# A change to a kernel

A Trainium2 kernel in raw Bass. Each change is traced through the code before it is run; then its result is given, and at the end why.

## The inputs

From the reference program:

~~~python
D_MODEL = 1024
BATCH = 1
SEQ = 1024
DEPTH = 2
DEC_BATCH = 8
DEC_SEQ = 8
PAST_LEN = 2048
PAGE_SIZE = 128
N_A = DEPTH // 2
N_B = DEPTH - N_A
D_RNN = D_MODEL
N_LRU_BLOCKS = 4
LRU_BW = D_RNN // N_LRU_BLOCKS
CONV_W = 4
C_GATE = 8.0
N_HEADS = 16
N_KV_HEADS = 4
HEAD_DIM = 64
GROUP = N_HEADS // N_KV_HEADS
WINDOW = 128
ATTN_BLOCK = WINDOW
N_BUCKETS = 32
MAX_DISTANCE = 128
D_FF = 3 * D_MODEL
FFN_CONV_W = 3
EPS = 1e-6
NEG_INF = -1e30
kernel_name = "yoco_rglru_swa_sink_convffn_step"
~~~

The reference program's inputs, by name, type and shape:

~~~text
x_prompt: float32 [1, 1024, 1024]
x_sample: float32 [8, 8, 1024]
state_lru_h: float32 [1, 8, 1024]
state_lru_conv: float32 [1, 8, 3, 1024]
state_ffn_conv: float32 [2, 8, 2, 3072]
cache_k_win: float32 [8, 128, 4, 64]
cache_v_win: float32 [8, 128, 4, 64]
a_norm: float32 [1, 1024]
a_w_in: float32 [1, 1024, 2048]
a_conv_w: float32 [1, 4, 1024]
a_conv_b: float32 [1, 1024]
a_gate_r_w: float32 [1, 4, 256, 256]
a_gate_r_b: float32 [1, 1024]
a_gate_i_w: float32 [1, 4, 256, 256]
a_gate_i_b: float32 [1, 1024]
a_lambda: float32 [1, 1024]
a_w_out: float32 [1, 1024, 1024]
kv_norm: float32 [1024]
w_kv: float32 [1024, 512]
b_kv: float32 [512]
k_norm: float32 [64]
b_norm: float32 [1, 1024]
w_q: float32 [1, 1024, 1024]
b_q: float32 [1, 1024]
q_norm: float32 [1, 64]
sinks: float32 [1, 16]
w_o: float32 [1, 1024, 1024]
b_o: float32 [1, 1024]
rel_bias: float32 [32, 16]
f_norm: float32 [2, 1024]
f_w_up: float32 [2, 1024, 6144]
f_conv_w: float32 [2, 3, 3072]
f_conv_b: float32 [2, 3072]
f_w_down: float32 [2, 3072, 1024]
~~~

## The kernel

This version passes the check below. Parts that the changes do not touch are left out, as marked.

~~~python
from contextlib import ExitStack
import numpy as np
import concourse.bass as bass
from concourse import mybir
P = 128
F32 = mybir.dt.float32
F32R = mybir.dt.float32r
ACT = mybir.ActivationFunctionType
ALU = mybir.AluOpType
AX_X = mybir.AxisListType.X
ds = bass.ds
D = 1024
SEQ = 1024
DEC_B = 8
DEC_T = 8
NS = DEC_B * DEC_T
T = SEQ + NS
KD = D // P
LRU_BLOCKS = 4
# ... lines 20 to 23 left out
HEADS = 16
KV_HEADS = 4
HD = 64
WIN = 128
NB = SEQ // WIN
LS = WIN + DEC_T
BUCKETS = 32
# ... lines 31 to 35 left out
FB = 6
NFB = FT // FB
FV = 384
# ... lines 39 to 42 left out
N_Q = N_KV + 2
N_O = N_Q + KD // 2
N_F1 = N_O + KD // 2
N_END = N_F1 + NFB * (FB + KD // 2)
(C_ANORM, C_CONVW, C_CONVB, C_RB, C_IB, C_LAM, C_KVN, C_BN, C_FN, C_BO, C_BQ, C_BKV, C_SCONV, C_SH) = \
    (0, 1, 5, 6, 7, 8, 9, 10, 11, 13, 14, 15, 16, 40)
NPROW = 48
N_PRM, N_FRM = 18, 10
NPB = 3
LROW = 36
NFROW = 40
F_W, F_B, F_S = 0, 3, 4
class Tally:
    def __init__(self, eng, sem):
        self.eng, self.sem, self.at = eng, sem, 0
    def mark(self, ins):
        ins.then_inc(self.sem, 1)
        self.at = self.at + 1
    def settle(self):
        self.eng.wait_ge(self.sem, self.at)
def wait(eng, sem, value):
    if not isinstance(value, int) or value > 0:
        eng.wait_ge(sem, value)
def build(nc, A):
    with ExitStack() as ctx:
        def sem(name):
            return ctx.enter_context(nc.semaphore(name))
# ... lines 70 to 79 left out
        nhi = take("nhi", [P, KD, T], F32R)
        nlo = take("nlo", [P, KD, T], F32R)
# ... lines 82 to 93 left out
        lstash = pcol[:, :, C_SCONV:C_SCONV + LROW]
# ... lines 95 to 111 left out
        xrows = at("xrows", [P, 9, D], F32, reg_h)
        prow = xrows[NS:NS + NPROW, 8, :]
# ... lines 114 to 133 left out
        ps = ctx.enter_context(nc.psum_tensor("ps", [P, 8, 512], F32))
        raw_ready = [sem(f"raw_ready{s}") for s in range(2)]
        hi_ready = [sem(f"hi_ready{s}") for s in range(2)]
# ... lines 137 to 143 stand in the diff
        sq_dve = sem("sq_dve")
        tr_ready = sem("tr_ready")
        tr_act = sem("tr_act")
        tr_dve = sem("tr_dve")
        dve_seq = sem("dve_seq")
        pool_seq = sem("pool_seq")
        sq_done = sem("sq_done")
        sq_added = sem("sq_added")
# ... lines 152 to 170 left out
        scan_done = sem("scan_done")
        hlast_done = sem("hlast_done")
# ... lines 173 to 178 stand in the diff
        win_out = sem("win_out")
        y_out = sem("y_out")
# ... lines 181 to 210 left out
        strip_dram = nc.dram_tensor("strip", [HEADS * P * FV], F32, kind="Internal").ap()
# ... lines 212 to 214 left out
        def chunk(c):
            return ds(CHUNKS[c][0], CHUNKS[c][1])
# ... lines 217 to 221 left out
        def gate_tiles(c, m):
            if m == 0:
                return t1[:, :], t2[:, :]
            if isinstance(c, int) and c == LRU_BLOCKS - 1:
                return tlast[:, 0, :], tlast[:, 1, :]
            return tuple(z[:, ds(2 * c + 2 + i, 1), :].rearrange("p o t -> p (o t)") for i in range(2))
        def requests(ap):
            return ap.rearrange("p (b t) -> p b t", b=DEC_B)
# ... lines 230 to 243 stand in the diff
                return (ps[:, bank_no, 0:4 * NPROW].rearrange("p (k c) -> p k c", k=4), pcol[:, 4 * h:4 * h + 4, 0:NPROW])
            if job[0] == "f":
# ... lines 246 to 248 left out
            _, tt, h = job
# ... lines 250 to 254 left out
        n_set_act, n_set_dve = (NSET + 1) // 2, NSET // 2
# ... lines 256 to 259 left out
        def end_out(m):
            tt, h = ends[m]
# ... lines 262 to 278 left out
        def prep_jobs():
            jobs = []
            for m in range(4):
                outs = []
                for q in range(4):
                    blk, a = 2 * m + q // 2, q % 2
                    src = (t1, t2)[a]
# ... lines 286 to 297 left out
                jobs.append((outs, ps[:, (6 + m) % 8, :], kct[:, m // 2, 512 * (m % 2):512 * (m % 2) + 512]))
            return jobs
# ... lines 300 to 314 stand in the diff
                    eng.wait_ge(rows_in[0], 16)
                wait(eng, lo_ready[s], n)
                eng.dma_start(raw[s][:, 0:cols].rearrange("p (k n) -> p k n", n=P), src).then_inc(raw_ready[s], 16)
# ... lines 318 to 323 left out
            def lru_loads(c):
# ... lines 325 to 327 left out
                    load(4 * c + 1, s, w_cols(w_in, c * 256 + s * P), KD * P)
# ... lines 329 to 338 stand in the diff
                for r, src in ((0, A["f_conv_w"][layer]), (3, A["f_conv_b"][layer:layer + 1, :]),
                               (4, A["state_ffn_conv"][layer].rearrange("b w d -> (b w) d"))):
                    eng.dma_start(frow[o + r:o + r + src.shape[0], :], src).then_inc(frm_in, 16)
                    count += 1
            with nc.allow_non_contiguous_dma(reason="64 single elements each"):
                for e in range(2):
                    for i, name in enumerate(("q_norm", "k_norm")):
                        src = A[name][0, :] if name == "q_norm" else A[name]
# ... lines 347 to 351 left out
            with nc.allow_non_contiguous_dma(reason="a few single elements"):
                eng.dma_start(sinkb[:, :], bass.AP(A["sinks"].tensor, 0, [[0, P], [1, HEADS]])).then_inc(sink_in, 16)
                for r in range(4):
                    for j in range(4):
                        p0 = 32 * r + DEC_T * j
                        src = bass.AP(A["sinks"].tensor, j, [[0, DEC_T], [4, KV_HEADS], [1, 1]])
# ... lines 358 to 364 left out
            def ffn(layer, n0):
                up, down = A["f_w_up"][layer], A["f_w_down"][layer]
                with eng.Fori(0, NFB) as b:
# ... lines 368 to 370 left out
                    with eng.Fori(0, KD // 2) as i:
                        for s in range(2):
                            src = down.rearrange("(k p) n -> p k n", p=P)[:, ds(b * FB, FB), ds(i * 256 + s * P, P)]
# ... lines 374 to 379 left out
            for t in range(KD):
                a, j, n, s = t // 4, t % 4, N_Q + t // 2, t % 2
                eng.wait_ge(lo_ready[s], n)
                for e in range(2):
                    dst = raw[s][:, :].rearrange("p (k e d) -> p k e d", k=KD, e=2)[:, :, e, :]
                    eng.dma_start(dst, wq[:, :, a, e, j, :]).then_inc(raw_ready[s], 16)
            def attention_data():
# ... lines 387 to 390 left out
                for g in range(KV_HEADS):
                    src = bass.AP(strip_dram.tensor, WIN - 1 + 4 * g * P * FV, [[FV - 1, P], [P * FV, 4], [1, 2 * WIN]])
                    eng.dma_start(bias[:, 4 * g:4 * g + 4, :], src).then_inc(bias_in[g], 16)
                    if g == 0:
                        eng.dma_start(cv[:, :, :], cache["v"]).then_inc(cv_in, 16)
                        for r in range(4):
                            for j in range(4):
                                src = bass.AP(strip_dram.tensor, WIN - 1 + j * P * FV,
# ... lines 399 to 415 left out
            for t in range(KD):
# ... lines 417 to 420 left out
                for e in range(2):
                    for a in range(2):
                        dst = raw[s][HD * e:HD * e + HD, a * 512:a * 512 + 512].rearrange("p (j n) -> p j n", j=4)
                        eng.dma_start(dst, wo[:, a, e, :, t * P:(t + 1) * P]).then_inc(raw_ready[s], 16)
            ffn(1, N_F1)
            for g in range(3):
                eng.wait_ge(tr_dve, TR_DVE_END[g])
                eng.wait_ge(tr_act, TR_ACT_END[g])
                if g < 2:
                    dst = A["y_prompt"][0, 384 * g:384 * g + 384, :].rearrange("(i p) d -> p i d", p=P)
                    eng.dma_start(dst, yrows[:, 3 * g:3 * g + 3, :]).then_inc(y_out, 16)
                else:
                    dst = A["y_prompt"][0, 768:1024, :].rearrange("(i p) d -> p i d", p=P)
                    eng.dma_start(dst, yrows[:, 6:8, :]).then_inc(y_out, 16)
# ... lines 435 to 447 left out
        def _(pe):
            pe.wait_ge(const_ready, 4)
            def set_up(first, end):
                for m in range(first, end):
                    job, bk = setup[m], SET_BANK[m]
                    before_m = [i for i in range(m) if SET_BANK[i] == bk]
                    if before_m:
                        pe.wait_ge(tr_act if before_m[-1] % 2 == 0 else tr_dve, before_m[-1] // 2 + 1)
                    if job[0] == "p":
                        pe.wait_ge(prm_in, 16 * N_PRM)
                        for i in range(4):
                            k = 4 * job[1] + i
                            last = pe.transpose(ps[:, bk, i * NPROW:(i + 1) * NPROW], prow[:, k * P:(k + 1) * P],
                                                ident[NS:NS + NPROW, NS:NS + NPROW])
                    elif job[0] == "f":
                        pe.wait_ge(frm_in, 16 * N_FRM)
                        for i in range(12):
                            k = 12 * job[1] + i
                            last = pe.transpose(ps[:, bk, i * NFROW:(i + 1) * NFROW], frow[:, k * P:(k + 1) * P],
                                                ident[0:NFROW, 0:NFROW])
# ... lines 468 to 474 stand in the diff
                                                ident[0:w, 0:w])
                    last.then_inc(tr_ready, 1)
            def piece(n, s, c, nk, mhi, mlo, before=None):
                wait(pe, bank_free[3 * s + c], n)
                out = bank(3 * s + c, c)
                for k in range(nk):
                    if before:
                        before(c, k)
                    w = ds(k * P, P)
                    pe.matmul(out, whi[s][:, w], mhi[:, k, chunk(c)], start=(k == 0), stop=False)
                    pe.matmul(out, whi[s][:, w], mlo[:, k, chunk(c)], start=False, stop=False)
                    last = pe.matmul(out, wlo[s][:, w], mhi[:, k, chunk(c)], start=False, stop=(k == nk - 1))
                last.then_inc(bank_ready[3 * s + c], 1)
            def unit(n, s, nk, mhi, mlo, before=None, stats_of=None):
                pe.wait_ge(hi_ready[s], n + 1)
                pe.wait_ge(lo_ready[s], n + 1)
                def stats_between(c, k):
                    if (c, k) == (1, nk - 2):
                        stats(stats_of, 0)
                for c in range(3):
# ... lines 495 to 501 stand in the diff
                if c == 2:
                    pe.wait_ge(stat_sqrt, 3 * v + 1)
                out = bank(6 + c % 2, c)
                last = pe.matmul(out, ones[:, :], t2[:, chunk(c)], start=True, stop=(v > 0))
                if v == 0:
# ... lines 507 to 538 stand in the diff
                else:
                    for s in range(2):
                        unit(4 * c, s, KD, nhi, nlo)
                for s in range(2):
                    unit(4 * c + 1, s, KD, nhi, nlo)
                pe.wait_ge(xc_lo, 2 * c + 2)
                for m in range(2):
                    for s in range(2):
                        unit(4 * c + 2 + m, s, 2, xchi, xclo)
# ... lines 548 to 550 left out
            def z_split(base_count):
                def before(c, k):
                    pe.wait_ge(z_lo, base_count + k + 1)
                return before
            for ks in (range(KD - 2), range(KD - 2, KD)):
                for s in range(2):
                    if ks[0] == 0:
                        pe.wait_ge(hi_ready[s], N_OUT + 1)
                        pe.wait_ge(lo_ready[s], N_OUT + 1)
                    for c in range(3):
# ... lines 561 to 567 stand in the diff
                            last = pe.matmul(out, wlo[s][:, w], nhi[:, k, chunk(c)], start=False, stop=(k == KD - 1))
                        if ks[0] > 0:
                            last.then_inc(bank_ready[3 * s + c], 1)
            with pe.Fori(1, KD // 2 - 1) as i:
# ... lines 572 to 599 left out
            def state_job(layer, m):
                if m == 0:
                    pe.wait_ge(stash_done, KD + (layer + 1) * FT)
                    if layer == 0:
                        pe.wait_ge(hlast_done, KD)
# ... lines 605 to 610 left out
            def head_stat(i, c):
# ... lines 612 to 614 left out
                src = ksq if i == 1 else y
# ... lines 616 to 755 left out
                transposes(i)
            values(NSTEP - 1)
# ... lines 758 to 764 stand in the diff
                    unit(N_O + i, s, KD, nhi, nlo)
            for s in range(2):
                unit(N_F1 - 1, s, KD, nhi, nlo, stats_of=3 if s == 1 else None)
# ... lines 768 to 773 left out
            for m, (tt, h) in enumerate(ends):
                if m >= 8:
                    pe.wait_ge(tr_act if m % 2 == 0 else tr_dve,
                               (n_set_act if m % 2 == 0 else n_set_dve) + (m - 8) // 2 + 1)
                w = P if tt < 8 else NS
                for i in range(4):
                    last = pe.transpose(ps[0:w, m % 8, i * P:(i + 1) * P], x[:, 4 * h + i, tt * P:tt * P + w],
                                        ident[:, :])
# ... lines 782 to 806 stand in the diff
                    view, dst = job_out(setup[m], SET_BANK[m])
                    act.activation(dst, view, ACT.Copy).then_inc(tr_act, 1)
            def prep(n, s, cols, phase=""):
                act.wait_ge(raw_ready[s], raw_count_at(n, phase))
                wait(act, bank_ready[3 * s + 2], n)
# ... lines 812 to 815 left out
            def square(v, k, c):
                act.wait_ge(sq_added, sq_base(v) + 3 * k + c - 2)
                act.activation(t1[:, chunk(c)], x[:, k, chunk(c)], ACT.Square).then_inc(sq_done, 1)
            def root(v, c):
                act.wait_ge(stat_ready, 3 * v + c + 1)
                act.activation(rstd[:, chunk(c)], bank(6 + c % 2, c), ACT.Sqrt, bias=epst[:, 0:1])\
                   .then_inc(stat_sqrt, 1)
            def norm_hi(u, v, chunks, between=None):
                for c in chunks:
                    w = CHUNKS[c][1]
                    for k in range(KD):
                        act.wait_ge(xn_mult, 24 * u + 8 * c + k + 1)
# ... lines 828 to 840 stand in the diff
            set_up(0, SET_END[0])
            squares_in(0)
            set_up(SET_END[0], SET_END[1])
            root(0, 0)
# ... lines 845 to 855 stand in the diff
                gp, gs = sp_view(convin, hist)
                wait(act, conv_done, convs)
                wait(act, stash_done, stashes)
# ... lines 859 to 866 left out
            def lru_block(c, last):
                for s in range(2):
                    n, kt = 4 * c, 2 * c + s
                    evac_conv(s, n, 3, 2 * kt, kt)
# ... lines 871 to 877 stand in the diff
                        b = 3 * s + ch
                        act.wait_ge(bank_ready[b], n + 1)
                        apart()
                        act.activation(z[:, ds(2 * c + s, 1), chunk(ch)], bank(b, ch).rearrange("p (o t) -> p o t", o=1),
                                       ACT.Gelu_apprx_tanh).then_inc(bank_free[b], 1)
                        if ch == 1:
                            prep(n + 1, s, 2 * P)
                if last:
                    act.wait_ge(bank_ready[5], 4 * c + 2)
# ... lines 887 to 893 stand in the diff
                        for ch in range(3):
                            b = 3 * s + ch
                            apart()
                            act.wait_ge(bank_ready[b], n + 1)
                            act.activation(t[:, chunk(ch)], bank(b, ch), ACT.Sigmoid,
                                           bias=pcol[:, ds(kt, 1), col]).then_inc(bank_free[b], 1)
                            if ch == 1:
                                prep(n + 1, s, 2 * P if m == 0 else KD * P)
                for m in range(2):
                    n, kt = 4 * c + 2 + m, 2 * c + m
                    t = gate_tiles(c, m)[0]
                    act.wait_ge(bank_free[2], n + 1)
                    apart()
                    act.activation(rstd[:, :], t, ACT.Tanh, scale=sp[:, 0, ds(kt, 1)]).then_inc(tanh_done, 1)
                    apart()
                    act.wait_ge(tanh_done, kt + 1)
                    act.activation(t, t, ACT.Exp, scale=sp[:, 1, ds(kt, 1)]).then_inc(a_ready, 1)
                    act.wait_ge(one_a2, kt + 1)
                    act.activation(y[:, :], y[:, :], ACT.Sqrt).then_inc(root_ready, 1)
# ... lines 913 to 916 left out
            for k in range(KD - 2, KD):
                act.wait_ge(z_ready, k + 1)
                act.activation(nhi[:, k, :], z[:, k, :], ACT.Copy).then_inc(z_hi, 1)
            def residual(n, i, v, last_cols, phase, last=False, u=None):
                for s in range(2):
                    for c in range(3):
# ... lines 923 to 927 left out
                        act.wait_ge(sq_added, sq_base(v) + 6 * i + 3 * s + c - 2)
                        apart()
                        act.activation(t1[:, chunk(c)].rearrange("p (o t) -> p o t", o=1),
                                       x[:, ds(2 * i + s, 1), chunk(c)], ACT.Square).then_inc(sq_done, 1)
# ... lines 932 to 971 left out
            def state_copy(layer, m):
                _, view, dst = state_jobs(layer)[m]
# ... lines 974 to 994 left out
            def kv_out(m, s, c):
                b = 3 * s + c
                dst = kf[:, s, chunk(c)] if m == 0 else (t1, t2)[s][:, chunk(c)]
# ... lines 998 to 1044 left out
            def prep_out(ms):
                for m in ms:
                    if m % 2 == 0:
                        _, view, dst = jobs[m]
# ... lines 1049 to 1111 left out
            for m in range(len(ends)):
                if m % 2 == 0:
                    act.wait_ge(tr_ready, NSET + m + 1)
                    view, dst = end_out(m)
# ... lines 1116 to 1118 left out
        def _(dve):
# ... lines 1120 to 1126 left out
            def set_up(first, end):
                for m in range(first + 1, end, 2):
                    dve.wait_ge(tr_ready, m + 1)
                    view, dst = job_out(setup[m], SET_BANK[m])
                    dve.tensor_copy(dst, view).then_inc(tr_dve, 1)
# ... lines 1132 to 1135 left out
            def recip(v, c):
                dve.wait_ge(stat_sqrt, 3 * v + c + 1)
                seq.mark(dve.reciprocal(rstd[:, chunk(c)], rstd[:, chunk(c)]))
            def norm(u, gain, v, chunks, between=None):
                order = [(c, k) for c in chunks for k in range(KD)]
                for j in range(len(order) + 1):
                    i = 8 * order[0][0] + j
                    if j < len(order):
                        c, k = order[j]
                        if k == 0 and v is not None:
                            seq.settle()
                        if i >= 2:
                            dve.wait_ge(xn_lo, 24 * u + i - 1)
                        dve.scalar_tensor_tensor(y[:, ds((k % 2) * 384, CHUNKS[c][1])], x[:, k, chunk(c)],
                                                 pcol[:, k, gain:gain + 1], rstd[:, chunk(c)], ALU.mult, ALU.mult)\
                           .then_inc(xn_mult, 1)
                    if j >= 1:
                        c, k = order[j - 1]
                        dve.wait_ge(xn_mult, 24 * u + i)
                        dve.wait_ge(xn_hi, 24 * u + i)
                        dve.tensor_tensor(nlo[:, k, chunk(c)], y[:, ds((k % 2) * 384, CHUNKS[c][1])],
# ... lines 1157 to 1163 stand in the diff
                dve.wait_ge(tr_dve, SET_END[c] // 2)
# ... lines 1165 to 1174 stand in the diff
                            seq.settle()
                        else:
                            ins.then_inc(sq_dve, 1)
            set_up(0, SET_END[0])
            squares_in(0)
            set_up(SET_END[0], SET_END[1])
            recip(0, 0)
            squares_in(1)
            prep(0, 0, KD * P)
            prep(0, 1, KD * P)
# ... lines 1185 to 1192 stand in the diff
            seq.mark(dve.tensor_scalar(spt[:, 2, :], lam, -1.0, 0.0, ALU.mult, ALU.max))
            seq.mark(dve.tensor_scalar(spt[:, 3, :], lam, 0.0, None, ALU.max))
            seq.settle()
            dve.tensor_tensor(spt[:, 0, :], spt[:, 2, :], spt[:, 3, :], ALU.add).then_inc(sp_ready, 1)
# ... lines 1197 to 1221 left out
            def conv(taps, hist, w, b, hists, free_banks, n, before):
# ... lines 1223 to 1228 left out
                for i in range(taps):
                    t = taps - 1 - i
                    for o, g, m in ((yp, gp[:, t:t + SEQ], "p"), (ys, gs[:, :, t:t + DEC_T], "s")):
                        if i == 0:
                            ins = dve.tensor_scalar(o, g, w(t), b, ALU.mult, ALU.add)
                        else:
                            ins = dve.scalar_tensor_tensor(o, g, w(t), o, ALU.mult, ALU.add)
# ... lines 1236 to 1240 left out
                        seq.settle()
            def lru_block(c, last, start):
# ... lines 1243 to 1251 stand in the diff
                    dve.tensor_tensor(xclo[:, s, :], y[:, :], xchi[:, s, :].bitcast(F32), ALU.subtract)\
# ... lines 1253 to 1263 stand in the diff
                for m in range(2):
# ... lines 1265 to 1272 stand in the diff
                    seq.mark(dve.tensor_tensor(tb, tb, y[:, :], ALU.mult))
                    seq.settle()
                    dve.wait_ge(a_ready, kt + 1)
                    seq.mark(dve.tensor_tensor(y[:, :], ta, ta, ALU.mult))
                    seq.settle()
                    dve.scalar_tensor_tensor(y[:, :], y[:, :], 1.0, rstd[:, :], ALU.add, ALU.mult).then_inc(one_a2, 1)
                    first1, first2 = (requests(t[:, SEQ:T])[:, :, 0] for t in (ta, tb))
                    h0 = pcol[:, ds(kt, 1), C_SH:C_SH + DEC_B].rearrange("p o b -> p (o b)")
                    seq.mark(dve.tensor_tensor(h0a[:, :], first1, h0, ALU.mult))
                    seq.settle()
                    seq.mark(dve.tensor_scalar(first1, first1, 0.0, None, ALU.mult))
                    dve.wait_ge(root_ready, kt + 1)
                    seq.mark(dve.tensor_tensor(tb, tb, y[:, :], ALU.mult))
# ... lines 1286 to 1295 stand in the diff
            with dve.Fori(1, LRU_BLOCKS - 1) as c:
                lru_block(c, False, start + c * per)
            lru_block(LRU_BLOCKS - 1, True, start + (LRU_BLOCKS - 1) * per)
            assert seq.at == start + LRU_BLOCKS * per, (seq.at, start, per)
# ... lines 1300 to 1305 stand in the diff
                    for c in range(3):
                        if v is not None and s == 1 and c == 2:
                            recip(v, 0)
                            norm(u, gain, v, [0], lambda k: prep(n + 1, 1, next_cols) if k == 5 else None)
# ... lines 1310 to 1312 left out
                        if bias_col is None:
                            ins = dve.tensor_tensor(xt, bank(b, c), xt, ALU.add)
                        else:
                            ins = dve.scalar_tensor_tensor(xt, bank(b, c), pcol[:, ds(2 * i + s, 1), bias_col], xt,
# ... lines 1317 to 1393 left out
            for m in range(1, len(jobs), 2):
                if m == 7:
                    head_norm(2 + KD - 1, qz[:, KD - 1, :], 0)
                _, view, dst = jobs[m]
                dve.wait_ge(prep_tr, m + 1)
                dve.tensor_copy(dst, view).then_inc(prep_dve, 1)
            def before_exp(i):
# ... lines 1401 to 1417 left out
                else:
                    m = 2
                    w = pb[i % NPB][:, :, :].rearrange("p a b -> p (a b)")[:, 0:2 * LS].rearrange("p (h s) -> p h s", h=2)
                    for h in range(2):
                        ins = dve.scalar_tensor_tensor(w[:, h, :], ps[:, 2 * (i % 2), h * LS:(h + 1) * LS], SCALE,
# ... lines 1423 to 1445 left out
            def take_out(i):
# ... lines 1447 to 1449 left out
                src = ps[h0:h0 + HD, 6 + i % 2, :]
                if b < NB:
                    dst = qz[h0:h0 + HD, 4 * a:4 * a + 4, b * WIN:(b + 1) * WIN]
                    dve.tensor_copy(dst, src.rearrange("p (j q) -> p j q", j=4)).then_inc(o_copied, 1)
                else:
                    dst = qz[h0:h0 + HD, 4 * a:4 * a + 4, SEQ:T].rearrange("p j (r t) -> p j r t", r=DEC_B)
# ... lines 1456 to 1458 left out
            for a in range(2):
                src = qz[:, 4 * a:4 * a + 4, SEQ:T].rearrange("p j (r t) -> p r j t", r=DEC_B)
                dst = convin[:, 256 * a:256 * a + 256].rearrange("p (r j t) -> p r j t", r=DEC_B, j=4)
                dve.tensor_copy(dst, src).then_inc(qs_ready, 1)
# ... lines 1463 to 1471 left out
            for k in range(KD):
                dve.wait_ge(z_hi, KD + k + 1)
                dve.tensor_tensor(nlo[:, k, :], qz[:, k, :], nhi[:, k, :].bitcast(F32), ALU.subtract).then_inc(z_lo, 1)
# ... lines 1475 to 1479 left out
            for m in range(len(ends)):
                if m % 2 == 1:
                    dve.wait_ge(tr_ready, NSET + m + 1)
                    view, dst = end_out(m)
                    dve.tensor_copy(dst, view).then_inc(tr_dve, 1)
        @block.gpsimd
        def _(pool):
# ... lines 1487 to 1491 left out
            def sum_squares(v):
                for c in range(3):
                    seq.mark(pool.memset(t2[:, chunk(c)], 0.0))
                seq.settle()
                with pool.Fori(0, KD) as k:
                    for c in range(3):
                        pool.wait_ge(sq_done, sq_base(v) + 3 * k + c + 1)
# ... lines 1499 to 1506 stand in the diff
                    pool.tensor_copy(t2[:, chunk(c)], t).then_inc(sq_added, 1)
                else:
                    pool.wait_ge(sq_added, i)
                    pool.tensor_tensor(t2[:, chunk(c)], t2[:, chunk(c)], t, ALU.add).then_inc(sq_added, 1)
            pool.wait_ge(tr_act, n_set_act)
            pool.wait_ge(tr_dve, n_set_dve)
            def history(hist, src, convs, stashes):
                _, gs = sp_view(convin, hist)
                wait(pool, conv_done, convs)
                wait(pool, stash_done, stashes)
                pool.tensor_copy(gs[:, :, 0:hist], src.rearrange("p o (b w) -> p (o b) w", b=DEC_B))\
                    .then_inc(hist_ready, 1)
            def new_state(hist, dst_p, dst_s, b, n):
                gp, gs = sp_view(convin, hist)
                pool.wait_ge(bank_free[b], n + 1)
# ... lines 1522 to 1542 stand in the diff
                    g = base + f
                    history(2, fcol[:, ds(f, 1), 20 * layer + F_S:20 * layer + F_S + 16], 2 * (KD + g), KD + g)
                    _, gs = sp_view(convin, 2)
                    gp, _ = sp_view(convin, 2)
                    pool.wait_ge(conv_done, 2 * (KD + g) + 2)
                    pool.tensor_copy(fstash[:, ds(f, 1), 0:2], gp[:, SEQ:SEQ + 2].rearrange("p (o w) -> p o w", o=1))
# ... lines 1549 to 1554 stand in the diff
            pool.dma_start(strip_in_sb[0:BUCKETS, FV:FV + HEADS], A["rel_bias"]).then_inc(strip_in, 16)
            pool.dma_start(strip_in_sb[:, 0:FV], A["onehot"]).then_inc(strip_in, 16)
            for i in range(NSTEP):
# ... lines 1558 to 1565 left out
                pool.tensor_tensor(w, w, inv.broadcast_to([P, m, w.shape[2]]), ALU.mult).then_inc(p_ready, 1)
            pool.wait_ge(z_hi, KD + 1)
# ... lines 1568 to 1572 left out
def onehot_strip():
# ... lines 1574 to 1580 left out
    rows = np.zeros((BUCKETS + 1, FV), np.float32)
    rows[bucket[valid], np.arange(FV)[valid]] = 1.0
# ... lines 1583 to 1589 left out
def kernel(**inputs):
# ... lines 1591 to 1595 left out
    arrays, A = {}, {}
    for name, a in [*inputs.items(), ("onehot", onehot_strip())]:
        a = _np.ascontiguousarray(a)
        arrays[f"in_{name}"] = a
        A[name] = nc.dram_tensor(f"in_{name}", a.shape, _mybir.dt.from_np(a.dtype), kind="ExternalInput").ap()
    for name, shape in _OUTS:
        A[name] = nc.dram_tensor(f"out_{name}", shape, _mybir.dt.float32, kind="ExternalOutput").ap()
# ... lines 1603 to 1605 left out
~~~

## The check

Each version is built for the chip and then run in the instruction-level simulator with its race detector on. The run must end, and the outputs must be finite and agree with the reference within bounds. A version can fail by a data race, a semaphore race, a deadlock, NaN or inf, wrong values, a read of memory that it has not written, or a refusal by the build. The simulator fills memory that was never written with NaN and refuses most reads of bytes that still belong to an earlier tile. The race detector takes semaphore waits and drains, with what follows from them, as order. Queue order serves between TensorE's matmuls and transposes, except in the row-tile case below; on another engine it does not order a compute instruction's write after an earlier compute instruction's read, whatever the distance. It also counts as data races, when nothing orders them, two engines on one PSUM bank and 32-partition quadrant, reads included; two matmuls from different row tiles of one tiling mode into one bank and quadrant; and two Pool instructions in which different Q7 cores both read or both write the same 16 partitions, the cores being counted from each operand's start partition. A wait on an engine's compute instruction covers its earlier compute instructions. Most reads of SBUF or PSUM bytes last written under another tensor's name are refused, padding included.

## Change 1, to the kernel above

~~~diff
--- before.py
+++ after.py
@@ -137,7 +137,7 @@
         lo_ready = [sem(f"lo_ready{s}") for s in range(2)]
         bank_ready = [sem(f"bank_ready{b}") for b in range(6)]
         bank_free = [sem(f"bank_free{b}") for b in range(6)]
-        rows_in = [sem(f"rows_in{i}") for i in range(3)]
+        rows_in = [sem(f"rows_in{i}") for i in range(9)]
         const_ready = sem("const_ready")
         prm_in = sem("prm_in")
         frm_in = sem("frm_in")
@@ -173,6 +173,7 @@
         z_ready = sem("z_ready")
         z_hi = sem("z_hi")
         z_lo = sem("z_lo")
+        z_lo_pool = sem("z_lo_pool")
         fst_tr = sem("fst_tr")
         fst_cp = sem("fst_cp")
         states_out = sem("states_out")
@@ -230,14 +231,16 @@
         def w_cols(w, col):
             return w.rearrange("(k p) n -> p k n", p=P)[:, :, ds(col, P)]
         setup = [("x", tt, half) for tt in range(3) for half in range(2)]
+        setup += [("x", tt, half) for tt in range(3, 6) for half in range(2)]
         setup += [("p", half) for half in range(2)]
-        setup += [("x", tt, half) for tt in range(3, 9) for half in range(2)]
+        setup += [("x", tt, half) for tt in range(6, 9) for half in range(2)]
         setup += [("f", half) for half in range(2)]
-        SET_BANK = [0, 1, 2, 3, 4, 5] + [0, 1] + [2, 3, 4, 5, 0, 1] + [2, 1, 4, 5, 2, 1] + [4, 5]
-        SET_END = [8, 14, 22]
+        SET_BANK = [0, 1, 2, 3, 4, 5] + [0, 1, 2, 3, 4, 5] + [0, 1] + [2, 1, 4, 5, 2, 1] + [4, 5]
+        SET_END = [6, 14, 22]
+        SQ_ACT = [4, 6, 6]
         NSET = len(setup)
         def sq_base(v):
-            return 0 if v == 0 else 24 * v - 12
+            return 0 if v == 0 else 24 * v - 24 + sum(SQ_ACT)
         def job_out(job, bank_no):
             if job[0] == "p":
                 h = job[1]
@@ -300,15 +303,32 @@
         block = ctx.enter_context(nc.Block())
         @block.sync
         def _(eng):
-            def token_rows(g):
-                if g < 2:
-                    src = A["x_prompt"][0, 384 * g:384 * g + 384, :].rearrange("(i p) d -> p i d", p=P)
-                    eng.dma_start(xrows[:, 3 * g:3 * g + 3, :], src).then_inc(rows_in[g], 16)
+            def token_rows(tt):
+                if tt < 8:
+                    src, dst = A["x_prompt"][0, tt * P:(tt + 1) * P, :], xrows[:, tt, :]
                 else:
-                    src = A["x_prompt"][0, 768:1024, :].rearrange("(i p) d -> p i d", p=P)
-                    eng.dma_start(xrows[:, 6:8, :], src).then_inc(rows_in[g], 16)
-                    eng.dma_start(xrows[0:NS, 8, :], A["x_sample"].rearrange("b t d -> (b t) d"))\
-                       .then_inc(rows_in[g], 16)
+                    src, dst = A["x_sample"].rearrange("b t d -> (b t) d"), xrows[0:NS, 8, :]
+                eng.dma_start(dst, src).then_inc(rows_in[tt], 16)
+            def parameter_rows():
+                rows = [(0, A["a_norm"]), (1, A["a_conv_w"][0]), (5, A["a_conv_b"]), (6, A["a_gate_r_b"]),
+                        (7, A["a_gate_i_b"]), (8, A["a_lambda"]), (9, A["kv_norm"].rearrange("(a d) -> a d", a=1)),
+                        (10, A["b_norm"]), (11, A["f_norm"]), (13, A["b_o"]),
+                        (16, A["state_lru_conv"][0].rearrange("b w d -> (b w) d")), (40, A["state_lru_h"][0])]
+                count = 0
+                for r, src in rows:
+                    eng.dma_start(prow[r:r + src.shape[0], :], src).then_inc(prm_in, 16)
+                    count += 1
+                bq = A["b_q"].rearrange("o (a e j d) -> o a e j d", a=2, e=2, j=4)
+                for e in range(2):
+                    for a in range(2):
+                        dst = prow[14:15, a * 512:a * 512 + 512].rearrange("o (j e d) -> o j e d", j=4, e=2)[:, :, e, :]
+                        eng.dma_start(dst, bq[:, a, e, :, :]).then_inc(prm_in, 16)
+                        count += 1
+                for h in range(2):
+                    eng.dma_start(prow[15:16, 512 * h:512 * h + 512], A["b_kv"].rearrange("(a d) -> a d", a=1))\
+                       .then_inc(prm_in, 16)
+                    count += 1
+                assert count == N_PRM, count
             def load(n, s, src, cols):
                 if not isinstance(n, int):
                     n = eng.snap(eng.to_reg(n))
@@ -329,10 +349,12 @@
                 for m in range(2):
                     load(4 * c + 2 + m, 0, gate_w(A["a_gate_r_w"], c, m), 2 * P)
                     load(4 * c + 2 + m, 1, gate_w(A["a_gate_i_w"], c, m), 2 * P)
-            token_rows(0)
-            token_rows(1)
+            for tt in range(6):
+                token_rows(tt)
+            parameter_rows()
             conv_loads(0)
-            token_rows(2)
+            for tt in range(6, 9):
+                token_rows(tt)
             count = 0
             for layer in range(2):
                 o = 20 * layer
@@ -468,7 +490,7 @@
                     else:
                         _, tt, h = job
                         w = P if tt < 8 else NS
-                        pe.wait_ge(rows_in[tt // 3], 32 if tt >= 6 else 16)
+                        pe.wait_ge(rows_in[tt], 16)
                         for i in range(4):
                             k = 4 * h + i
                             last = pe.transpose(ps[:, bk, i * w:(i + 1) * w], xrows[0:w, tt, k * P:(k + 1) * P],
@@ -495,7 +517,7 @@
                     piece(n, s, c, nk, mhi, mlo, before if stats_of is None else stats_between)
             def stats(v, c):
                 if v == 0:
-                    pe.wait_ge(sq_added, 4 * c + 4)
+                    pe.wait_ge(sq_added, sum(SQ_ACT[:c + 1]))
                     pe.wait_ge(sq_dve, c + 1)
                 else:
                     pe.wait_ge(sq_added, sq_base(v) + 22 + c)
@@ -507,32 +529,38 @@
                     last = pe.matmul(out, ones[:, :], convin[:, ds(384, CHUNKS[c][1])], start=False, stop=True)
                 last.then_inc(stat_ready, 1)
             def first_pair(n, u, v, slots=None):
-                if v is not None:
+                if v:
                     stats(v, 1)
+                def first_piece(c, k):
+                    if (c, k) == (0, KD - 2):
+                        stats(0, 1)
+                    if (c, k) == (1, KD // 2):
+                        stats(0, 2)
+                    normed(u)(c, k)
                 for c in range(3):
                     for s in range(2):
                         if c == 0:
                             pe.wait_ge(hi_ready[s], n + 1)
                             pe.wait_ge(lo_ready[s], n + 1)
-                        piece(n, s, c, KD, nhi, nlo, normed(u) if s == 0 else None)
+                        piece(n, s, c, KD, nhi, nlo,
+                              None if s else first_piece if v == 0 and c < 2 else normed(u))
                         if (c, s) == (0, 1) and v:
                             stats(v, 2)
                         if slots:
                             slots(2 * c + s)
-                    if c == 0 and v == 0:
-                        set_up(SET_END[1], SET_END[2])
-                        stats(0, 2)
-                        pe.wait_ge(tr_act, n_set_act)
-                        pe.wait_ge(tr_dve, n_set_dve)
+                        if (v, c, s) == (0, 0, 1):
+                            set_up(SET_END[1], SET_END[2])
+                            pe.wait_ge(tr_act, n_set_act)
+                            pe.wait_ge(tr_dve, n_set_dve)
             def normed(u):
                 def before(c, k):
                     if k % 2 == 0:
                         pe.wait_ge(xn_lo, 24 * u + 8 * c + k + 2)
                 return before
             set_up(0, SET_END[1])
+            stats(0, 0)
             pe.wait_ge(tr_act, SET_END[1] // 2)
             pe.wait_ge(tr_dve, SET_END[1] // 2)
-            stats(0, 0)
             def lru_block(c, first=False):
                 if first:
                     first_pair(0, 0, 0)
@@ -561,7 +589,10 @@
                         if ks[0] == 0:
                             pe.wait_ge(bank_free[3 * s + c], N_OUT)
                         for k in ks:
-                            pe.wait_ge(z_lo, k + 1)
+                            if k < KD - 2:
+                                pe.wait_ge(z_lo_pool, k + 1)
+                            else:
+                                pe.wait_ge(z_lo, k - (KD - 2) + 1)
                             w, out = ds(k * P, P), bank(3 * s + c, c)
                             pe.matmul(out, whi[s][:, w], nhi[:, k, chunk(c)], start=(k == 0), stop=False)
                             pe.matmul(out, whi[s][:, w], nlo[:, k, chunk(c)], start=False, stop=False)
@@ -758,7 +789,7 @@
             pe.wait_ge(sc_read, NSTEP)
             pe.wait_ge(pt_copied, NSTEP)
             pe.wait_ge(o_copied, NSTEP)
-            unit(N_O, 0, KD, nhi, nlo, z_split(KD))
+            unit(N_O, 0, KD, nhi, nlo, z_split(2))
             unit(N_O, 1, KD, nhi, nlo)
             with pe.Fori(1, KD // 2 - 1) as i:
                 for s in range(2):
@@ -782,25 +813,6 @@
                 last.then_inc(tr_ready, 1)
         @block.scalar
         def _(act):
-            rows = [(0, A["a_norm"]), (1, A["a_conv_w"][0]), (5, A["a_conv_b"]), (6, A["a_gate_r_b"]),
-                    (7, A["a_gate_i_b"]), (8, A["a_lambda"]), (9, A["kv_norm"].rearrange("(a d) -> a d", a=1)),
-                    (10, A["b_norm"]), (11, A["f_norm"]), (13, A["b_o"]),
-                    (16, A["state_lru_conv"][0].rearrange("b w d -> (b w) d")), (40, A["state_lru_h"][0])]
-            count = 0
-            for r, src in rows:
-                act.dma_start(prow[r:r + src.shape[0], :], src).then_inc(prm_in, 16)
-                count += 1
-            bq = A["b_q"].rearrange("o (a e j d) -> o a e j d", a=2, e=2, j=4)
-            for e in range(2):
-                for a in range(2):
-                    dst = prow[14:15, a * 512:a * 512 + 512].rearrange("o (j e d) -> o j e d", j=4, e=2)[:, :, e, :]
-                    act.dma_start(dst, bq[:, a, e, :, :]).then_inc(prm_in, 16)
-                    count += 1
-            for h in range(2):
-                act.dma_start(prow[15:16, 512 * h:512 * h + 512], A["b_kv"].rearrange("(a d) -> a d", a=1))\
-                   .then_inc(prm_in, 16)
-                count += 1
-            assert count == N_PRM, count
             def set_up(first, end):
                 for m in range(first, end, 2):
                     act.wait_ge(tr_ready, m + 1)
@@ -828,13 +840,13 @@
                         act.activation(nhi[:, k, chunk(c)], y[:, ds((k % 2) * 384, w)], ACT.Copy).then_inc(xn_hi, 1)
                         if between:
                             between(k)
-                        if k == 3 and c < 2 and v is not None and (v, c) != (0, 0):
+                        if k == (3 if v else 5) and c < 2 and v is not None and (v, c) != (0, 0):
                             root(v, c + 1)
             def squares_in(c):
                 act.wait_ge(tr_act, SET_END[c] // 2)
                 act.wait_ge(tr_dve, SET_END[c] // 2)
-                for k in range(4):
-                    i = 4 * c + k
+                for k in range(SQ_ACT[c]):
+                    i = sum(SQ_ACT[:c]) + k
                     wait(act, sq_added, i - 1 if i >= 2 else 0)
                     act.activation(t1[:, ds((i % 2) * 384, CHUNKS[c][1])], x[:, k, chunk(c)], ACT.Square)\
                        .then_inc(sq_done, 1)
@@ -845,11 +857,10 @@
             squares_in(1)
             prep(0, 0, KD * P)
             prep(0, 1, KD * P)
-            norm_hi(0, 0, [0])
-            root(0, 1)
+            norm_hi(0, 0, [0], lambda k: root(0, 1) if k == 6 else None)
             set_up(SET_END[1], SET_END[2])
-            squares_in(2)
-            norm_hi(0, 0, [1, 2])
+            norm_hi(0, 0, [1], lambda k: squares_in(2) if k == 3 else None)
+            norm_hi(0, 0, [2])
             act.wait_ge(sp_ready, 1)
             act.activation(spt[:, 1, :], spt[:, 0, :], ACT.Exp, scale=-1.0).then_inc(sp_exp, 1)
             def evac_conv(s, n, hist, convs, stashes):
@@ -871,7 +882,8 @@
                     prep(n + 1, s, KD * P)
                     act.wait_ge(conv_done, 2 * kt + 2)
                     act.activation(xchi[:, s, :], y[:, :], ACT.Copy).then_inc(xc_hi, 1)
-                wait(act, scan_done, 2 * c)
+                wait(act, hlast_done, 2 * c)
+                wait(act, z_ready, 2 * c)
                 for s in range(2):
                     n = 4 * c + 1
                     for ch in range(3):
@@ -887,7 +899,6 @@
                     for k in range(KD - 2):
                         act.wait_ge(z_ready, k + 1)
                         act.activation(nhi[:, k, :], z[:, k, :], ACT.Copy).then_inc(z_hi, 1)
-                wait(act, scan_done, 2 * c)
                 for m in range(2):
                     n, kt = 4 * c + 2 + m, 2 * c + m
                     for s, t, col in zip(range(2), gate_tiles(c, m), (C_RB, C_IB)):
@@ -1157,7 +1168,7 @@
                                           nhi[:, k, chunk(c)].bitcast(F32), ALU.subtract).then_inc(xn_lo, 1)
                         if between:
                             between(k)
-                        if k == 5 and c < 2 and v is not None and (v, c) != (0, 0):
+                        if k == 5 and c < 2 and v:
                             recip(v, c + 1)
             def squares_in(c):
                 dve.wait_ge(tr_act, SET_END[c] // 2)
@@ -1165,10 +1176,10 @@
                 wait(dve, stat_ready, c)
                 w = CHUNKS[c][1]
                 part, total = convin[:, 0:w], convin[:, 384:384 + w]
-                for k in range(4, KD):
-                    seq.mark(dve.tensor_tensor(part if k > 4 else total, x[:, k, chunk(c)], x[:, k, chunk(c)], ALU.mult))
+                for k in range(SQ_ACT[c], KD):
+                    seq.mark(dve.tensor_tensor(part if k > SQ_ACT[c] else total, x[:, k, chunk(c)], x[:, k, chunk(c)], ALU.mult))
                     seq.settle()
-                    if k > 4:
+                    if k > SQ_ACT[c]:
                         ins = dve.tensor_tensor(total, total, part, ALU.add)
                         if k < KD - 1:
                             seq.mark(ins)
@@ -1185,8 +1196,9 @@
             norm(0, C_ANORM, 0, [0])
             recip(0, 1)
             set_up(SET_END[1], SET_END[2])
-            squares_in(2)
-            norm(0, C_ANORM, 0, [1, 2])
+            norm(0, C_ANORM, 0, [1], lambda k: squares_in(2) if k == 3 else None)
+            recip(0, 2)
+            norm(0, C_ANORM, 0, [2])
             dve.wait_ge(sq_dve, 3)
             seq.mark(dve.memset(convin[:, 0:CONV_W - 1], 0.0))
             lam = pcol[:, :, C_LAM]
@@ -1243,9 +1255,7 @@
                 seq.at = start
                 for s in range(2):
                     n, kt = 4 * c, 2 * c + s
-                    wait(dve, hlast_done, 2 * c)
                     wait(dve, xc_lo, kt)
-                    wait(dve, z_ready, 2 * c)
                     conv(CONV_W, 3, lambda t: pcol[:, ds(kt, 1), C_CONVW + t], pcol[:, ds(kt, 1), C_CONVB], kt + 1,
                          (3 * s, 3 * s + 1, 3 * s + 2), n, lambda: prep(n + 1, s, KD * P))
                     dve.wait_ge(xc_hi, kt + 1)
@@ -1253,11 +1263,6 @@
                        .then_inc(xc_lo, 1)
                 for s in range(2):
                     prep(4 * c + 2, s, 2 * P)
-                if last:
-                    for k in range(KD - 2):
-                        dve.wait_ge(z_hi, k + 1)
-                        dve.tensor_tensor(nlo[:, k, :], z[:, k, :], nhi[:, k, :].bitcast(F32), ALU.subtract)\
-                           .then_inc(z_lo, 1)
                 for m in range(2):
                     for s in range(2):
                         prep(4 * c + 3 + m, s, 2 * P if m == 0 else KD * P)
@@ -1265,8 +1270,6 @@
                     n, kt = 4 * c + 2 + m, 2 * c + m
                     ta, tb = gate_tiles(c, m)
                     dve.wait_ge(xc_lo, 2 * c + 2)
-                    wait(dve, hlast_done, kt)
-                    wait(dve, z_ready, kt)
                     seq.mark(dve.tensor_tensor(y[:, :], xchi[:, m, :].bitcast(F32), xclo[:, m, :].bitcast(F32), ALU.add))
                     seq.settle()
                     dve.wait_ge(bank_free[5], n + 1)
@@ -1286,10 +1289,12 @@
                     seq.settle()
                     seq.mark(dve.tensor_tensor(first2, first2, h0a[:, :], ALU.add))
                     seq.settle()
-                    dve.tensor_tensor_scan(y[:, :], ta, tb, 0.0, ALU.mult, ALU.add).then_inc(scan_done, 1)
-                    dve.wait_ge(scan_done, kt + 1)
-                    zt = z[:, ds(kt, 1), :].rearrange("p o t -> p (o t)")
-                    dve.tensor_tensor(zt, zt, y[:, :], ALU.mult).then_inc(z_ready, 1)
+                    dve.tensor_tensor_scan(tb, ta, tb, 0.0, ALU.mult, ALU.add).then_inc(scan_done, 1)
+                    if last:
+                        dve.wait_ge(scan_done, kt + 1)
+                        dve.wait_ge(z_ready, kt)
+                        zt = z[:, ds(kt, 1), :].rearrange("p o t -> p (o t)")
+                        dve.tensor_tensor(zt, zt, tb, ALU.mult).then_inc(z_ready, 1)
             start = seq.at
             per = 2 * 2 * (CONV_W - 1) + 2 * 7
             lru_block(0, False, start)
@@ -1300,6 +1305,7 @@
             for k in range(KD - 2, KD):
                 dve.wait_ge(z_ready, k + 1)
                 dve.wait_ge(z_hi, k + 1)
+                dve.wait_ge(hlast_done, KD)
                 dve.tensor_tensor(nlo[:, k, :], z[:, k, :], nhi[:, k, :].bitcast(F32), ALU.subtract).then_inc(z_lo, 1)
             def residual(n, i, next_cols, bias_col=None, last=False, v=None, u=None, gain=None):
                 for s in range(2):
@@ -1499,8 +1505,7 @@
                         pool.wait_ge(sq_added, sq_base(v) + 3 * k + c - 2)
                         pool.tensor_tensor(t2[:, chunk(c)], t2[:, chunk(c)], t1[:, chunk(c)], ALU.add)\
                             .then_inc(sq_added, 1)
-            for i in range(12):
-                c, k = i // 4, i % 4
+            for i, (c, k) in enumerate((c, k) for c in range(3) for k in range(SQ_ACT[c])):
                 t = t1[:, ds((i % 2) * 384, CHUNKS[c][1])]
                 pool.wait_ge(sq_done, i + 1)
                 if k == 0:
@@ -1522,21 +1527,31 @@
                 pool.tensor_copy(dst_p, gp[:, SEQ:SEQ + hist].rearrange("p (o w) -> p o w", o=1))
                 pool.tensor_copy(dst_s.rearrange("p o (b w) -> p (o b) w", b=DEC_B), gs[:, :, DEC_T:])\
                     .then_inc(stash_done, 1)
-            def lru_block(c):
+            def lru_block(c, last):
                 for s in range(2):
                     kt = 2 * c + s
                     history(3, pcol[:, ds(kt, 1), C_SCONV:C_SCONV + 24], 2 * kt, kt)
                     pool.wait_ge(hist_ready, kt + 1)
                     new_state(3, lstash[:, ds(kt, 1), 32:35], lstash[:, ds(kt, 1), 0:24], 3 * s + 2, 4 * c)
+                if last:
+                    for k in range(KD - 2):
+                        pool.wait_ge(z_hi, k + 1)
+                        pool.tensor_tensor(nlo[:, k, :], z[:, k, :], nhi[:, k, :].bitcast(F32), ALU.subtract)\
+                            .then_inc(z_lo_pool, 1)
                 for m in range(2):
                     kt = 2 * c + m
+                    h = gate_tiles(c, m)[1]
                     pool.wait_ge(scan_done, kt + 1)
-                    pool.tensor_copy(lstash[:, ds(kt, 1), 35:36], y[:, SEQ - 1:SEQ].rearrange("p (o t) -> p o t", o=1))
+                    if not last:
+                        zt = z[:, ds(kt, 1), :].rearrange("p o t -> p (o t)")
+                        pool.tensor_tensor(zt, zt, h, ALU.mult).then_inc(z_ready, 1)
+                    pool.tensor_copy(lstash[:, ds(kt, 1), 35:36], h[:, SEQ - 1:SEQ].rearrange("p (o t) -> p o t", o=1))
                     pool.tensor_copy(lstash[:, ds(kt, 1), 24:32].rearrange("p o b -> p (o b)"),
-                                     requests(y[:, SEQ:T])[:, :, DEC_T - 1]).then_inc(hlast_done, 1)
-            lru_block(0)
-            with pool.Fori(1, LRU_BLOCKS) as c:
-                lru_block(c)
+                                     requests(h[:, SEQ:T])[:, :, DEC_T - 1]).then_inc(hlast_done, 1)
+            lru_block(0, False)
+            with pool.Fori(1, LRU_BLOCKS - 1) as c:
+                lru_block(c, False)
+            lru_block(LRU_BLOCKS - 1, True)
             def ffn(layer):
                 base = layer * FT
                 with pool.Fori(0, FT) as f:
@@ -1549,6 +1564,7 @@
                     pool.tensor_copy(fstash[:, ds(f, 1), 2:18].rearrange("p o (b w) -> p (o b) w", b=DEC_B),
                                      gs[:, :, DEC_T:]).then_inc(stash_done, 1)
             pool.wait_ge(z_ready, KD)
+            pool.wait_ge(hlast_done, KD)
             sum_squares(1)
             ffn(0)
             sum_squares(2)
~~~

### Trace

1. The diff, in order.
- `rows_in` grows from 3 to 9 semaphores; `z_lo_pool` is new.
- `setup`, `SET_BANK`, `SET_END` are reordered; `SQ_ACT = [4, 6, 6]`; `sq_base` follows it.
- Sync: one DMA per token tile; the parameter-row DMAs move here from `act`.
- PE: `rows_in[tt]` waits, new `stats` counts, `first_piece` holding stats(0,1) and stats(0,2), `stats(0, 0)` moved, z pieces wait on two semaphores, `z_split(2)`.
- ACT: `root` and `squares_in(2)` are placed inside `norm_hi`; waits become `hlast_done` and `z_ready`.
- DVE: the same placement in `norm`; several waits removed; the scan writes `tb`; the z product stays only in the last block.
- Pool: takes the z product for blocks 0 to 2 and nlo for k < 6; reads `h` instead of `y`.

2. Set-up tables. Jobs 0-5 are tiles 0-2, 6-11 tiles 3-5, 12-13 "p", 14-19 tiles 6-8, 20-21 "f". `SET_BANK` has 6+6+2+6+2 = 22 entries. Job 12 (bank 0) follows job 6, tr_act >= 4; job 13 follows 7, tr_dve >= 4; job 15 (bank 1) follows 13, tr_dve >= 7; job 18 (bank 2) follows 14, tr_act >= 8; job 21 (bank 5) follows 17. Each index has the parity of its consumer. Jobs 14-21 use banks 1, 2, 4, 5 while c = 0 pieces own 0 and 3, and PE then waits `n_set_act` and `n_set_dve` before c = 1. No two users share a bank.

3. DMA counts. `parameter_rows` issues 12 + 4 + 2 = 18 = N_PRM, and PE waits 16 * N_PRM. Each `rows_in[tt]` receives one increment of 16, and PE waits 16. With one DMA per semaphore, no other transfer can fill the count, which is the hazard the Trainium skill's DMA page describes for DMAs sharing one. The remaining `eng.wait_ge(rows_in[0], 16)` can still be met.

4. Square counts. ACT makes 4+6+6 = 16 squares; Pool enumerates the same (c, k) pairs with the same slot i % 2. Stats wait for 4, 10, 16. `sq_base(1)` = 24-24+16 = 16 and `sq_base(2)` = 40, 24 apart, as `sum_squares` adds. DVE with SQ_ACT 6 writes `total` at k = 6, `part` at k = 7, and the sum goes straight to `sq_dve`; with 4, the middle sums are marked and settled. Counts agree.

5. Could the new interleaving deadlock at chunk 0? PE at (0, 6) issues stats(0,1) before waiting xn_lo >= 8; earlier it needs at most xn_lo >= 6. ACT blocks in `root(0, 1)` after its k = 6 copy, xn_hi = 7, so DVE can reach xn_lo = 7. stats(0,1) needs sq_added 10, from Pool's adds, and sq_dve 2; both rest on squares issued by the end of `squares_in(1)`, before either norm begins. `stat_ready` reaches 2 and ACT continues to k = 7. No cycle here.

6. Chunk 1. PE at (1, 4) runs stats(0,2) having needed xn_lo >= 12 at k = 2. DVE calls `squares_in(2)` after the xn_lo of k = 3, which is 12; its `stat_ready` wait is 2, met. ACT calls it after k = 3, xn_hi = 12, which DVE needed. DVE has by then issued the multiply of k = 4, so ACT resumes. At k = 5 ACT runs `root(0, 2)`, needing stat_ready 3; PE needs sq_added 16, sq_dve 3 and stat_sqrt 1, all available without k = 6. DVE calls `recip(0, 1)` and `recip(0, 2)` explicitly, and `and v` removes the inner ones, so each chunk is inverted once. The settle at k == 0 orders the reciprocal before its readers.

7. `convin`: does Pool's first `history`, with zero waits, clash with `squares_in(2)`, now later? The squares use columns 0 to 767; the sample part must lie past the prompt's 1024 columns if `sp_view` (left out) puts it after `gp`, whose slices reach SEQ + 2. ACT's evacuation follows stat_ready 3 (from `root(0, 2)`), so PE's read is over; the `memset` waits sq_dve 3.

8. `y` lost its `hlast_done` guards. Does Pool still read it? Both copies now take `h`. The remaining y users in the recurrence blocks are DVE and ACT. The conv of block c+1 writes y after `tb * y`, which is marked and settled. Between s = 0 and s = 1, `wait(dve, xc_lo, kt)` covers the subtraction, which itself waited for ACT's copy through xc_hi. For m = 1 the y write follows the same settled product. The removed waits had only Pool's read and the scan's old write of y to guard.

9. `tb` now holds h. Block c, m = 0 uses t2; m = 1 uses z[2c+3]. Who overwrites them? ACT's Gelu in block c+1 writes z[2c+2] and z[2c+3], and its Sigmoid writes t1 and t2. Both come after `wait(act, hlast_done, 2 * c)` with that block's c: at c = 1 it needs 2, so Pool has finished kt = 0 and 1, product included. Pool had waited scan_done, so DVE's reads of ta are covered too. For c = 3 the tiles are `tlast`, so z[6], z[7] are free by hlast_done >= 6. The scan in place reads and writes each element of tb at the same position.

10. Pool's product: `zt = z[kt] * h` needs Gelu's z[kt]. scan_done follows DVE's a_ready wait, an ACT instruction later than the Gelu, so order holds. Pool read z[2c+1] as h in the previous block and writes it as zt now; the chain hlast_done, ACT, a_ready, scan_done orders that. All operands are SBUF on 128 partitions, so each core keeps its own 16, and Pool needs no PSUM.

11. `z_ready` has two incrementing engines. Pool gives 1 to 6; DVE in the last block waits `z_ready >= kt` (6, then 7) before each of its own. No wait up to 6 can be met by a DVE increment.

12. Pool nlo for k < 6: ACT waits `bank_ready[5]` at 4c+2 before overwriting nhi, so PE has finished reading both nhi and nlo; Pool waits z_hi k+1. PE waits z_lo_pool k+1 for k = 0..5, and z_lo 1 and 2 for k = 6, 7. The later split waits 2+k+1 against 2+8 increments. A hidden wait on z_lo would matter; none is printed. Pool stalling on z_hi in block 3 holds neither ACT nor DVE, since in that block neither waits on Pool after new_state until the tail's `hlast_done`; ACT's entry waits want only 6.

13. Tail: Pool zeroes t2 after z_ready KD and hlast_done KD, so DVE's read of tb = t2 is over. ACT's first t1 square follows z_ready 8, after the scan's read of t1. DVE's tail waits hlast_done KD, covering `tlast`. rstd rewrites by tanh follow ACT's own one_a2 wait, so the removed scan_done wait left nothing open.

14. Weighing: no fault was found. The riskiest new access is Pool reading h out of t2 and z[2c+3] while ACT moves on to the next block, closed by `wait(act, hlast_done, 2 * c)`. What remains uncertain is in left-out lines: aliases of `tlast` and other waits on z_lo. The forecast is that the version should pass.

Verdict before the run: it passes the check (chance of passing: 86 in 100).

### Result

The version passed the check.

## Why change 1 passed

A near version failed with a data race:

~~~text
RaceCondition: Single-core race (core 0)
WRITE(t2_64) without proper synchronization with prior op READ(t2_64) which is Pool instruction #72, but this WRITE is only synchronized with Pool instructions through #63.
Prior Instruction I-12876 :  PL TensorCopy wait:S[scan_done]>=7 out=[dt.float32@pcol_65_set+363:[[416, 128], [1, 1]]] in=[dt.float32@t2_64_set+1023:[[1088, 128], [1, 1]]] 
Current Instruction I-12884 :  PL Memset out=[dt.float32@t2_64_set+768:[[1088, 128], [1, 320]]] mode=Const constant=0  update:S[pool_seq]++1
~~~

From that version to this one:

~~~diff
--- before.py
+++ after.py
@@ -1565,4 +1565,5 @@
                                      gs[:, :, DEC_T:]).then_inc(stash_done, 1)
             pool.wait_ge(z_ready, KD)
+            pool.wait_ge(hlast_done, KD)
             sum_squares(1)
             ffn(0)
~~~

The weakest place is the handover of `t2` at the end of the last recurrence block. With m == 0, `gate_tiles` gives `h` = `t2`, so Pool's two copies into `lstash` now read `t2`; earlier they read `y`. Pool then runs `sum_squares(1)`, whose memsets overwrite `t2`.

`pool.wait_ge(z_ready, KD)` does not order this. The last two `z_ready` increments come from DVE, which waits for `scan_done` and earlier `z_ready`, not for Pool's copies. The rule, stated in the check's terms, is that queue order on an engine other than TensorE does not order a compute instruction's write after an earlier compute instruction's read.

`pool.wait_ge(hlast_done, KD)` closes it: the second copy of each kt increments `hlast_done`, and a wait on it covers the first copy too.

The near version lacks that one line, and its message names this pair. The read is I-12876, Pool #72, with `scan_done` >= 7 (kt = 6), at `t2` column 1023. The write is I-12884, the memset of columns 768 to 1087, synchronized only through Pool #63. How this overlap behaves on a chip was not run.

The trace in hindsight. The forecast was right, but step 13 quoted the deciding wait for another access: it closed "DVE's read of tb = t2", which `z_ready` already covers, and never set Pool's own copies from `t2` against Pool's memset. Step 14 ranked Pool's reads of `h` as riskiest, but against ACT's next block, not against Pool's own memset.

Step 8 is false at "had only Pool's read and the scan's old write of y to guard": the removed `z_ready` waits also guarded the old z product's read of `y` on DVE. Other counts hold.

Step 7 rested on the unseen `sp_view`. The pass settles that for the simulator, with the doubts about `tlast` aliases and hidden `z_lo` waits.

To carry over. When a change makes an engine read a buffer that the same non-TensorE engine later overwrites, look for a semaphore wait covering that engine's own read; a wait on another engine's completion may not reach it.
